# A change to a kernel

A Trainium2 kernel in Tile. Each change is traced through the code before it is run; then its result is given, and at the end why.

## The inputs

From the reference program:

~~~python
D_MODEL = 1024
BATCH = 1
SEQ = 256
DEPTH = 2
N_MIXERS = 2
HEAD_DIM = 64
NSA_HEADS = D_MODEL // HEAD_DIM
NSA_KV_GROUPS = 4
NSA_HEADS_PER_GROUP = NSA_HEADS // NSA_KV_GROUPS
CMP_BLOCK = 32
CMP_STRIDE = 16
CMP_HIDDEN = 256
SLC_BLOCK = 64
SLC_TOPK = 16
WINDOW = 512
Q_BLOCK = 128
N_BRANCHES = 3
NSA_Q_WIDTH = NSA_HEADS * HEAD_DIM
NSA_KV_WIDTH = NSA_KV_GROUPS * HEAD_DIM
NSA_PROJ = NSA_Q_WIDTH + 2 * N_BRANCHES * NSA_KV_WIDTH + N_BRANCHES * NSA_HEADS
ROPE_THETA = 500000.0
ROPE_DIM = HEAD_DIM // 4
RWKV_HEAD_SIZE = 64
RWKV_HEADS = D_MODEL // RWKV_HEAD_SIZE
DECAY_LORA = 64
AAA_LORA = 64
MV_LORA = 32
GATE_LORA = 160
D_FF = 4 * D_MODEL
N_NSA = (DEPTH + N_MIXERS - 1) // N_MIXERS
N_RWKV = DEPTH // N_MIXERS
N_VRES = max(N_RWKV - 1, 0)
NORM_EPS = 1e-5
GN_EPS = 64e-5
NEG_INF = -1e30
SEL_FORCE = 1e30
kernel_name = "nsa_rwkv7_hybrid_trunk"
~~~

The reference program's inputs, by name, type and shape:

~~~text
x: float32 [1, 256, 1024]
norm_mix: float32 [2, 1024]
norm_mlp: float32 [2, 1024]
norm_final: float32 [1024]
mlp_w1: float32 [2, 1024, 4096]
mlp_w2: float32 [2, 4096, 1024]
nsa_w_in: float32 [1, 1024, 2608]
nsa_cmp_pe_k: float32 [1, 32, 64]
nsa_cmp_w1_k: float32 [1, 2048, 256]
nsa_cmp_w2_k: float32 [1, 256, 64]
nsa_cmp_pe_v: float32 [1, 32, 64]
nsa_cmp_w1_v: float32 [1, 2048, 256]
nsa_cmp_w2_v: float32 [1, 256, 64]
nsa_w_out: float32 [1, 1024, 1024]
rwkv_x_mix: float32 [1, 6, 1024]
rwkv_w_rkv: float32 [1, 3, 1024, 1024]
rwkv_w0: float32 [1, 1024]
rwkv_w1: float32 [1, 1024, 64]
rwkv_w2: float32 [1, 64, 1024]
rwkv_a0: float32 [1, 1024]
rwkv_a1: float32 [1, 1024, 64]
rwkv_a2: float32 [1, 64, 1024]
rwkv_g1: float32 [1, 1024, 160]
rwkv_g2: float32 [1, 160, 1024]
rwkv_k_k: float32 [1, 1024]
rwkv_k_a: float32 [1, 1024]
rwkv_r_k: float32 [1, 1024]
rwkv_ln_w: float32 [1, 1024]
rwkv_ln_b: float32 [1, 1024]
rwkv_w_out: float32 [1, 1024, 1024]
rwkv_v0: float32 [0, 1024]
rwkv_v1: float32 [0, 1024, 32]
rwkv_v2: float32 [0, 32, 1024]
~~~

## The kernel

This version passes the check below. Parts that the changes do not touch are left out, as marked.

~~~python
from contextlib import ExitStack
import numpy as np
import concourse.bass as bass
import concourse.tile as tile
from concourse import mybir
from concourse._compat import with_exitstack
F32 = mybir.dt.float32
F32R = mybir.dt.float32r
AF = mybir.ActivationFunctionType
ALU = mybir.AluOpType
AX = mybir.AxisListType
PSUM = bass.MemoryType.PSUM
D = 1024
S = 256
NT = S // 128
KT = D // 128
DFF = 4 * D
H = 16
DH = 64
G = 4
NCMP = 15
EPS = 1e-5
GN_EPS = 64e-5
SCALE = DH ** -0.5
NEG = -1e30
KAPPA = -0.5 * float(np.exp(-0.5))
C = 64
NCH = S // C
(V_GN0, V_GM0, V_GN1, V_GM1, V_MR, V_MW, V_MK, V_MV, V_MA, V_MG,
 V_A0, V_KK, V_KA, V_RK) = range(14)
NV = 14
NSA_ORDER = ("K a0 h0 h1 l2 q0 q1 q2 q3 h2 G l3 T0 s0 a1 h3 s1 w0 H q4 q5 q6 q7 w1 "
             "C0 T1 s2 C1 s3 s4 P0 v0 v1 w2 P1 v2 s5 w3 s6 w4 v3 w5 v4 v5 w6 s7 v6 w7 v7").split()
LAG = 2
TAIL = 4
NF = DFF // 128
NPERM, NMID, NSLOT = 12, 18, 29
def _mlp_order():
    o, done = [], 0
    for f in range(NF):
        o.append((0, f))
        if f >= LAG and done < NF - TAIL:
            o.append((1, done))
            done += 1
    return o + [(1, f) for f in range(done, NF)]
# ... lines 46 to 83 left out
CONST, COFF = _consts()
def _chunk_b(w, k0, c0):
    return w[k0 * 128:(k0 + 2) * 128, c0:c0 + 512].reshape(2, 128, 512).transpose(1, 0, 2).reshape(128, 1024)
def _chunk_a(w, c0):
    return w[:, c0:c0 + 128].reshape(8, 128, 128).transpose(1, 0, 2).reshape(128, 1024)
def _head_order():
    return [(2 * gp + s) * 4 + hg for gp in range(2) for hg in range(4) for s in range(2)]
def _prepare(i):
    i = {k: np.asarray(v) for k, v in i.items()}
# ... lines 93 to 105 left out
    def mlp(l):
        w2s = i["mlp_w2"][l].reshape(NF, 128, D)
        for j, f in _mlp_order():
            ch.append(w2s[f] if j else _chunk_a(i["mlp_w1"][l], f * 128))
    mlp(0)
    rkv = i["rwkv_w_rkv"][0]
# ... lines 112 to 117 left out
    def ktile(w):
        return f(w.reshape(-1, 128, w.shape[1]).transpose(1, 0, 2).reshape(128, -1))
# ... lines 120 to 139 left out
_INS = ["wb", "x", "wg", "cw1k", "cw1v", "cw2", "vecs", "l1", "w2", "a2", "g2", "rows", "cst"]
@with_exitstack
def trunk(ctx: ExitStack, tc: tile.TileContext, wb, x_in, wg, cw1k, cw1v, cw2, vecs_in, l1, w2, a2, g2, rows,
          cst_in, out, stage=99, dbg=None):
    nc = tc.nc
    mm = nc.tensor.matmul
    act = nc.scalar.activation
    V = nc.vector
    P = nc.gpsimd
    cons = ctx.enter_context(tc.tile_pool(name="cons", bufs=1))
    wpool = ctx.enter_context(tc.tile_pool(name="wpool", bufs=1))
    ps = ctx.enter_context(tc.tile_pool(name="ps", bufs=4, space=PSUM))
    x = cons.tile([128, NT, D], F32, name="x")
    cst = cons.tile([128, CONST.shape[1]], F32, name="cst")
    vec = cons.tile([128, vecs_in.shape[1]], F32, name="vec")
    def load_x(t):
        for cb in range(2):
            nc.sync.dma_start(x[:, t, cb * 512:(cb + 1) * 512], x_in[:, t, cb * 512:(cb + 1) * 512])
# ... lines 158 to 160 left out
    def cc(name, **kw):
        o, n = COFF[name]
        a = cst[:, o:o + n]
        if kw:
            pat = kw.pop("pat")
            a = a.rearrange(pat, **kw)
        return a
    def vcol(v, k):
        return vec[:, v * KT + k:v * KT + k + 1]
    ident = cc("ident")
    neg_half = cons.tile([128, NT], F32, name="neg_half")
    P.memset(neg_half, -0.5)
    act(cons.tile([128, NT], F32, name="warm"), neg_half, AF.Copy)
    def pmm(shape, name):
        return ps.tile(shape, F32, tag="mm", name=name)
    def pacc(name, shape=(128, 512)):
        return ps.tile(list(shape), F32, tag="acc", name=name)
    wnext = [0]
    def wchunk(pattern=None, alloc=None, **dims):
        n = wnext[0]
        wnext[0] += 1
        st = wpool.tile([128, 1024], F32, tag="wst", bufs=4, name=f"wst{n}")
        nc.sync.dma_start(st, wb[n])
        alloc = alloc or (lambda tag: wpool.tile([128, 1024], F32R, tag=tag, bufs=5, name=f"{tag}{n}"))
        wh = alloc("wh")
        act(wh, st, AF.Copy)
        wl = alloc("wl")
        V.tensor_tensor(wl, st, wh.bitcast(F32), op=ALU.subtract)
        if pattern is None:
            return wh, wl
# ... lines 191 to 195 left out
    def big(shape, name, dt=F32, lim=NSLOT, hi=False):
        i = next((j for j in free if hi and j >= NMID), None) or next(j for j in free if j < lim)
        free.remove(i)
        t_ = (cons if i < NPERM else slot_pool[i < NMID]).tile(shape, dt, tag=f"s{i}", name=name)
        held[id(t_)] = (i, t_)
        return t_
    def done(*tiles):
        for t_ in tiles:
            if isinstance(t_, list):
                done(*t_)
            else:
                free.append(held.pop(id(t_))[0])
    def halves(name, dt=F32, n=S, lim=NSLOT, hi=False):
        return [big([128, 4, n], f"{name}{i}", dt, lim, hi) for i in range(2)]
    def kt(h, k, n=1):
        return h[k // 4][:, k % 4] if n == 1 else h[k // 4][:, k % 4:k % 4 + n]
    def mm3(o, lh, ll, rh, rl, first, last):
        mm(o, lh, rh, start=first, stop=False)
        mm(o, lh, rl, start=False, stop=False)
        return mm(o, ll, rh, start=False, stop=last)
    def mean_sq(name, pool, scr=None):
        ms = pool.tile([128, NT], F32, name=f"ms_{name}")
        if scr is None:
            scr = pool.tile([128, D], F32, tag="scr", bufs=1, name=f"scr_{name}")
        for t in range(NT):
            act(scr, x[:, t], AF.Square, accum_out=ms[:, t:t + 1])
        V.tensor_scalar(ms, ms, 1.0 / D, EPS, op0=ALU.mult, op1=ALU.add)
        return ms
    def rsqrt(ms, name, pool):
        r = pool.tile([128, ms.shape[1]], F32, name=f"rs_{name}")
        P.tensor_tensor(r, ms, neg_half[:, :ms.shape[1]], op=ALU.pow)
        return r
    last_split = [None, None]
    def after_split():
        es = ExitStack()
        for i_ in last_split:
            es.enter_context(tc.issue_after(i_.ins))
        return es
    def transposed_split(src, gv, h, l, t, name, cbs=(0, 1)):
        sl = slice(t * 128, (t + 1) * 128)
        for k in (4 * cb for cb in cbs):
            p = pmm([128, 4, 128], f"{name}p")
            for j in range(4):
                nc.tensor.transpose(p[:, j], src[:, t, (k + j) * 128:(k + j + 1) * 128], ident)
            for j in range(4):
                hh = kt(h, k + j)[:, sl]
                last_split[0] = act(hh, p[:, j], AF.Copy, scale=vcol(gv, k + j))
                last_split[1] = V.scalar_tensor_tensor(kt(l, k + j)[:, sl], p[:, j], vcol(gv, k + j), hh.bitcast(F32),
                                                       op0=ALU.mult, op1=ALU.subtract)
    def gemm_b(hT, lT, evac, ncols, ahead=None):
        for _ in gemm_parts(hT, lT, evac, ncols, ahead):
            pass
    def gemm_parts(hT, lT, evac, ncols, ahead=None):
        for cb in range(ncols // 512):
            acc = [pacc(f"acc{t}") for t in range(NT)]
            for kh in range(4):
                wh, wl = ahead.pop(0) if ahead else wchunk("p (k c) -> p k c", k=2)
                for t in range(NT):
                    for k in range(2):
# ... lines 255 to 262 left out
    def out_proj(hT, lT, name, after, tail=TAIL, hold=(), own=2):
# ... lines 264 to 266 left out
        def slot(tag):
            extra.append(big([128, 1024], f"{name}{tag}", F32R))
            return extra[-1]
        def part(kh, cb, t):
            if (kh, cb) not in wch:
                with ExitStack() as he:
                    for x_ in hold[min(len(wch), len(hold) - 1)] if hold else ():
                        he.enter_context(tc.issue_after(x_))
                    wch[kh, cb] = wchunk("p (k c) -> p k c", slot if len(wch) >= 8 - own else None, k=2)
            if (t, cb) not in acc:
                acc[t, cb] = pacc(f"{name}a{t}{cb}")
# ... lines 278 to 290 left out
        for t in range(NT):
            rest = sorted(od[-tail:], key=lambda o: (o[0] > 1 and o[1] + 1, o)) if t else od[-tail:]
            for i, (kh, cb) in enumerate(rest):
                part(kh, cb, t)
# ... lines 295 to 300 left out
    def mlp_input(gv, name):
        h, l = halves(f"{name}h", F32R, lim=NMID), halves(f"{name}l", F32R, lim=NMID)
        return (h, l), lambda t, cb: transposed_split(x, gv, h, l, t, name, (cb,))
    def mlp(hl, name, after, early=lambda: None):
        h, l = hl
        with tc.tile_pool(name=f"mlp{name}", bufs=1) as mp:
            r2 = mp.tile([128, NT], F32, name=f"r2{name}")
            acc = [[pacc(f"mo{t}{cb}") for cb in range(2)] for t in range(NT)]
            qq, w2 = {}, {}
            def second(f, t, cbs=(0, 1)):
                qh, ql = qq[f]
                if f not in w2:
                  with after_split() if f < 2 else ExitStack():
                    w2[f] = wchunk(alloc=(lambda tag: mp.tile([128, 1024], F32R, name=f"t{tag}{f}")) if f >= NF - TAIL else None)
                w2h, w2l = w2[f]
                sl = slice(t * 128, (t + 1) * 128)
                for cb in cbs:
                    cs = slice(cb * 512, (cb + 1) * 512)
                    m_ = mm3(acc[t][cb], qh[:, sl], ql[:, sl], w2h[:, cs], w2l[:, cs], f == 0, f == NF - 1)
                return m_
            for j, f in _mlp_order():
# ... lines 322 to 324 left out
                elif not j:
                    with after_split() if f in (2, 3) else ExitStack():
                        w1h, w1l = wchunk("p (k c) -> p k c", k=8)
                    pu = pmm([128, S], "mu")
                    for k in range(KT):
                        mm3(pu, w1h[:, k], w1l[:, k], kt(h, k), kt(l, k), k == 0, k == KT - 1)
                    r = mp.tile([128, S], F32, name="mr", bufs=3)
                    act(r, pu, AF.Relu)
                    q = mp.tile([128, S], F32, name="mq", bufs=3)
                    act(q, r, AF.Square)
                    qh = mp.tile([128, S], F32R, name="mqh", bufs=TAIL + 2)
                    act(qh, q, AF.Copy)
                    ql = mp.tile([128, S], F32R, name="mql", bufs=TAIL + 2)
# ... lines 338 to 348 left out
            for t in range(NT):
                for cbs in ((0,), (1,)) if t else ((0, 1),):
                    with tc.issue_after(m_.ins) if t else ExitStack():
                        for f in range(NF - TAIL, NF):
                            m_ = second(f, t, cbs)
# ... lines 354 to 357 left out
    def nsa():
        with ExitStack() as es:
            pool = es.enter_context(tc.tile_pool(name="nsa", bufs=1))
            kc = [big([128, 2 * G, 2, DH], f"kc{t}") for t in range(NT)]
            ks = pool.tile([128, NT, 512], F32, name="ks")
            kw = pool.tile([128, NT, 512], F32, name="kw")
            q = pool.tile([128, NT, D], F32, name="q")
            gate = pool.tile([128, NT, 3, H], F32, name="gate")
            cosd = cc("cosd", pat="p (t d) -> p t d", t=NT)
            sind = cc("sind", pat="p (t d) -> p t d", t=NT)
            def rope(a, t, n):
                v = a[:, :n * DH].rearrange("p (h d) -> p h d", d=DH)
                u1 = pool.tile([128, n, 16], F32, tag="rope1", bufs=2, name="rope1")
                u2 = pool.tile([128, n, 16], F32, tag="rope2", bufs=2, name="rope2")
                c_ = cosd[:, t][:, None, :].to_broadcast([128, n, 16])
                V.tensor_tensor(u1, v[:, :, :16], c_, op=ALU.mult)
                V.tensor_tensor(u2[:, :, :8], v[:, :, 8:16], sind[:, t, :8][:, None, :].to_broadcast([128, n, 8]), op=ALU.mult)
                V.tensor_tensor(u2[:, :, 8:], v[:, :, :8], sind[:, t, 8:][:, None, :].to_broadcast([128, n, 8]), op=ALU.mult)
                V.tensor_tensor(v[:, :, :16], u1, u2, op=ALU.add)
# ... lines 377 to 385 left out
            def evac(cb, t, p):
                if cb == 0:
                    act(kc[t], p.rearrange("p (h d) -> p h d", d=DH)[:, :, None, :].to_broadcast([128, 2 * G, 2, DH]),
                        AF.Copy, scale=rstd[:, t:t + 1])
                    rope(kc[t].rearrange("p h a d -> p (h a d)"), t, 2 * G)
                    return
                dst = (None, ks[:, t], kw[:, t], q[:, t, :512], q[:, t, 512:])[cb]
                act(dst, p, AF.Copy, scale=rstd[:, t:t + 1])
                if cb < 3:
                    rope(dst, t, G)
                else:
                    rope(dst, t, 8)
            hT, lT = (lambda k, sl: kt(h, k)[:, sl]), (lambda k, sl: kt(l, k)[:, sl])
            gemm_b(hT, lT, evac, 1024, ahead)
            ahead += [wchunk("p (k c) -> p k c", k=2) for _ in range(4)]
            wgt = pool.tile([128, KT, 48], F32, name="wgt")
            nc.sync.dma_start(wgt, wg.rearrange("p (k c) -> p k c", k=KT))
            wgh = pool.tile([128, KT, 48], F32R, name="wgh")
            act(wgh, wgt, AF.Copy)
            wgl = pool.tile([128, KT, 48], F32R, name="wgl")
            V.tensor_tensor(wgl, wgt, wgh.bitcast(F32), op=ALU.subtract)
            def gates():
                pg = pmm([128, S], "pg")
                for k in range(KT):
                    mm3(pg[:48], wgh[:, k], wgl[:, k], kt(h, k), kt(l, k), k == 0, k == KT - 1)
                gT = pool.tile([128, S], F32, name="gT")
                act(gT[:48], pg[:48], AF.Copy)
                pg = pmm([128, NT, 48], "pgT")
                for t in range(NT):
                    nc.tensor.transpose(pg[:, t], gT[:48, t * 128:(t + 1) * 128], ident[:48, :48])
                hr = pool.tile([128, NT], F32, name="hr")
                V.tensor_scalar(hr, rstd, 0.5, None, op0=ALU.mult)
                for t in range(NT):
                    act(gate[:, t].rearrange("p b h -> p (b h)"), pg[:, t], AF.Tanh, scale=hr[:, t:t + 1])
                V.tensor_scalar(gate, gate, 0.5, 0.5, op0=ALU.mult, op1=ALU.add)
            kcb = pool.tile([128, 2, 32], F32, name="kcb")
            vcr = pool.tile([128, 2, 2, DH], F32, name="vcr")
            P.memset(kcb, 0.0)
            cp = pool
            w2t = cp.tile([128, 2, 2, DH], F32, name="w2t")
            nc.sync.dma_start(w2t, cw2.rearrange("p (a k d) -> p a k d", a=2, k=2))
            w1t, flat = [[], []], []
            def load_w1(i):
                for a, w1d in enumerate((cw1k, cw1v)):
                    w1t[a].append(cp.tile([128, 4, 256], F32, tag="w1t", bufs=4, name=f"w1t{a}{i}"))
                    nc.sync.dma_start(w1t[a][i], w1d[:, i * 1024:(i + 1) * 1024].rearrange("p (m c) -> p m c", m=4))
            load_w1(0)
            load_w1(1)
            for a in range(2):
                src = big([128, G, S], f"src{a}")
                for g in range(0, G, 2):
                    p = pmm([128, 2, S], "srcp")
                    for j in range(2):
                        for t in range(NT):
                            nc.tensor.transpose(p[:, j, t * 128:(t + 1) * 128],
                                                kc[t][:, a * G + g + j].rearrange("p a d -> p (a d)"), ident)
                    act(src[:64, g:g + 2, :], p[:64], AF.Copy)
                    V.tensor_copy(src[64:, g:g + 2, :S - 1], p[64:, :, 1:])
                fl = big([128, 16, G, 16], f"flat{a}")
                P.memset(fl[:, :, :, NCMP:], 0.0)
                flat.append(fl)
                for g in range(G):
                    sv = src[:, g, :]
                    s_ap = bass.AP(tensor=sv.tensor, offset=sv.offset, ap=[sv.ap[0], [2, 16], [16, NCMP]])
                    pe_ = vec[:, NV * KT + 16 * a:NV * KT + 16 * a + 16]
                    V.tensor_tensor(fl[:, :, g, :NCMP], s_ap, pe_[:, :, None].to_broadcast([128, 16, NCMP]), op=ALU.add)
                done(src)
            done(kc)
            gemm_b(hT, lT, lambda cb, t, p: evac(cb + 2, t, p), 512, ahead)
            ph = []
            def hidden(ms_):
                if not ph:
                    ph.append(pmm([128, 256], "ph"))
                for m in ms_:
                    for a in range(2):
                        mm(ph[0][a * 64:a * 64 + 64], flat[a][:, m].rearrange("p g n -> p (g n)"), w1t[a][m // 4][:, m % 4],
                           start=m == 0, stop=m == 15)
            u = cp.tile([128, 256], F32, name="gu")
            y = cp.tile([128, 256], F32, name="gy")
            def gelu():
                act(u, ph[0], AF.Copy)
                V.tensor_tensor(y, u, u, op=ALU.mult)
                V.tensor_scalar(y, y, 0.044715, 1.0, op0=ALU.mult, op1=ALU.add)
                V.tensor_tensor(y, y, u, op=ALU.mult)
                act(y, y, AF.Tanh, scale=float(np.sqrt(2.0 / np.pi)))
                V.tensor_scalar(y, y, 0.5, 0.5, op0=ALU.mult, op1=ALU.add)
                V.tensor_tensor(y, y, u, op=ALU.mult)
            hids = cp.tile([128, 2, 2, G, 16], F32, name="hids")
            ind2 = cc("ind2")
            def blocks():
                pht = pmm([128, 2, 128], "pht")
                for j in range(2):
                    nc.tensor.transpose(pht[:, j], y[:, j * 128:(j + 1) * 128], ident)
                V.tensor_copy(hids.rearrange("p j a g n -> p j (a g n)"), pht)
                hid = [hids[:, :, a] for a in range(2)]
                pk = pmm([128, G, 16], "pk")
                for s in range(2):
                    for j in range(2):
                        mm(pk[s * 64:(s + 1) * 64].rearrange("p g n -> p (g n)"), w2t[:, 0, j], hid[0][:, j].rearrange("p g n -> p (g n)"), start=j == 0, stop=j == 1)
                for s in range(2):
                    V.tensor_copy(kcb[s * 64:(s + 1) * 64, :, s * 16:(s + 1) * 16],
                                  pk[s * 64:(s + 1) * 64].rearrange("p (a b) n -> p a b n", b=2)[:, :, s, :])
                for gp in range(2):
                    hr_ = cp.tile([128, 2, 4, 32], F32, name="hrep", bufs=2)
                    V.tensor_copy(hr_, hid[1][:, :, 2 * gp:2 * gp + 2, :].rearrange("p j a n -> p j (a n)")[:, :, None, :]
                                  .to_broadcast([128, 2, 4, 32]))
                    pv = pmm([128, DH], "pv")
                    for j in range(2):
                        mm(pv, hr_[:, j].rearrange("p h n -> p (h n)"), w2t[:, 1, j], start=j == 0, stop=j == 1)
                    for s in range(2):
                        V.tensor_scalar(vcr[:, gp, s], pv, ind2[:, s:s + 1], None, op0=ALU.mult)
            att = es.enter_context(tc.tile_pool(name="att", bufs=1))
            qT, kT = [], []
            def keys():
                for gp in range(2):
                    kT.append(big([128, 2, 2, S], f"kT{gp}"))
                    for s in range(2):
                        P.memset(kT[gp][(1 - s) * 64:(2 - s) * 64, s], 0.0)
                    p = pmm([128, 2, S], "kTp")
                    for b, kk in enumerate((ks, kw)):
                        for t in range(NT):
                            nc.tensor.transpose(p[:, b, t * 128:(t + 1) * 128], kk[:, t, gp * 128:(gp + 1) * 128], ident)
                    for s in range(2):
                        V.tensor_copy(kT[gp][s * 64:(s + 1) * 64, s], p[s * 64:(s + 1) * 64])
            def queries(i):
                qT.append(big([128, 4, S], f"qT{i}"))
                for k in range(4 * i, 4 * i + 4, 2):
                    p = pmm([128, 2, S], "qTp")
                    for j in range(2):
                        for t in range(NT):
                            nc.tensor.transpose(p[:, j, t * 128:(t + 1) * 128], q[:, t, (k + j) * 128:(k + j + 1) * 128], ident)
                    act(qT[i][:, k % 4:k % 4 + 2], p, AF.Copy)
            cm = cc("cmask")
            oh, ol = [], []
            def scores(pr):
                gp, hg = divmod(pr, 4)
                st = att.tile([128, 3, 2, 2, 2], F32, name="st", bufs=3)
                es_ = []
                S0s = pmm([128, 2, 2, 128], "S0")
                for s in range(2):
                    S0 = S0s[:, s]
                    mm(S0, qT[gp][:, hg, 0:128], kT[gp][:, s, :, :128], start=True, stop=True)
                    S1 = pmm([128, 2, S], "S1")
                    mm(S1, qT[gp][:, hg, 128:256], kT[gp][:, s], start=True, stop=True)
                    e0 = att.tile([128, 2, 128], F32, name="e0", bufs=5)
                    e1 = att.tile([128, 2, S], F32, name="e1", bufs=5)
                    for t, e, p, m in ((0, e0, S0, cm[:, 128:]), (1, e1, S1, cm)):
                        for b in range(2):
                            V.tensor_tensor_reduce(out=e[:, b], in0=p[:, b], in1=m, op0=ALU.add, op1=ALU.min, scale=-SCALE,
                                                   scalar=3.0e38, accum_out=st[:, 0, s, t, b:b + 1])
                    for t, e in ((0, e0), (1, e1)):
                        for b in range(2):
                            act(e[:, b], e[:, b], AF.Exp, scale=-1.0, bias=st[:, 0, s, t, b:b + 1],
                                accum_out=st[:, 1, s, t, b:b + 1])
                    es_.append((e0, e1))
                V.reciprocal(st[:, 2], st[:, 1])
                for s in range(2):
                    V.tensor_tensor(st[:, 2, s], st[:, 2, s], gate[:, :, 1:3, 2 * pr + s], op=ALU.mult)
                return st, es_
            def weigh(pr, st, es_):
                pt0 = []
                p1 = pacc("p1").rearrange("p (s b q) -> p s b q", s=2, b=2)
                for s in range(2):
                    e0, e1 = es_[s]
                    for t, e in ((0, e0), (1, e1)):
                        for b in range(2):
                            V.tensor_scalar(e[:, b], e[:, b], st[:, 2, s, t, b:b + 1], None, op0=ALU.mult)
                    p0 = pacc("p0").rearrange("p (b q) -> p b q", b=2)
                    for b in range(2):
                        nc.tensor.transpose(p0[:, b, :128], e0[:, b], ident)
                        nc.tensor.transpose(p0[:, b, 128:], e1[:, b, :128], ident)
                        nc.tensor.transpose(p1[:, s, b], e1[:, b, 128:], ident)
                    pt = att.tile([128, 2, S], F32, name="pt0", bufs=4)
                    act(pt, p0, AF.Copy)
                    pt0.append(pt)
                pt1 = att.tile([128, 2, 2, 128], F32, name="pt1", bufs=2)
                V.tensor_copy(pt1, p1)
                return pt0, pt1
            def values(pr, pt0, pt1):
                gp, hg = divmod(pr, 4)
                po = pacc("po")
                mm(po[:, :S], vcr[hg * 32:(hg + 1) * 32, gp].rearrange("p s d -> p (s d)"),
                   pcT[hg * 32:(hg + 1) * 32, gp, :], start=True, stop=False)
                for b, vv in enumerate((ks, kw)):
                    for s in range(2):
                        vs = slice(256 + (2 * gp + s) * DH, 256 + (2 * gp + s + 1) * DH)
                        mm(po[s * 64:(s + 1) * 64, :S], vv[:, 0, vs], pt0[s][:, b], start=False, stop=False)
                    for s in range(2):
                        vs = slice(256 + (2 * gp + s) * DH, 256 + (2 * gp + s + 1) * DH)
                        mm(po[s * 64:(s + 1) * 64, 128:S], vv[:, 1, vs], pt1[:, s, b], start=False, stop=b == 1)
                act(kt(oh, pr), po[:, :S], AF.Copy)
                V.tensor_tensor(kt(ol, pr), po[:, :S], kt(oh, pr).bitcast(F32), op=ALU.subtract)
            pcT = att.tile([128, 2, S], F32, name="pcT")
            cneg = cc("cneg", pat="p (t n) -> p t n", t=NT)
            cval = cc("cvalid", pat="p (t n) -> p t n", t=NT)
            ce = [None, None]
            def compressed_scores(gp):
                sc = pmm([128, NT, 8, 16], "sc")
                for t in range(NT):
                    for j in range(4):
                        mm(sc[:, t, 2 * j:2 * j + 2].rearrange("p a n -> p (a n)"), qT[gp][:, j, t * 128:(t + 1) * 128],
                           kcb[:, gp], start=True, stop=True)
                ce[gp] = att.tile([128, NT, 8, 16], F32, name=f"ce{gp}")
                for t in range(NT):
                    V.tensor_tensor(ce[gp][:, t], sc[:, t], cneg[:, t][:, None, :].to_broadcast([128, 8, 16]), op=ALU.add)
            def compressed(gp):
                e = ce[gp]
                st = att.tile([128, 2, NT, 8], F32, name=f"cst_{gp}")
                V.tensor_reduce(st[:, 0], e, axis=AX.X, op=ALU.max)
                V.tensor_tensor(e, e, st[:, 0][:, :, :, None].to_broadcast([128, NT, 8, 16]), op=ALU.subtract)
                act(e, e, AF.Exp, scale=SCALE)
                V.tensor_reduce(st[:, 1], e, axis=AX.X, op=ALU.add)
                V.reciprocal(st[:, 1], st[:, 1])
                V.tensor_tensor(st[:, 1], st[:, 1], gate[:, :, 0, gp * 8:gp * 8 + 8], op=ALU.mult)
                V.tensor_tensor(e, e, st[:, 1][:, :, :, None].to_broadcast([128, NT, 8, 16]), op=ALU.mult)
                for t in range(NT):
                    V.tensor_tensor(e[:, t], e[:, t], cval[:, t][:, None, :].to_broadcast([128, 8, 16]), op=ALU.mult)
                p = pacc("pcp", [128, NT, 128])
                for t in range(NT):
                    nc.tensor.transpose(p[:, t], e[:, t].rearrange("p h n -> p (h n)"), ident)
                V.tensor_copy(pcT[:, gp], p.rearrange("p t q -> p (t q)"))
            sc_, we_ = {}, {}
            for o in NSA_ORDER:
                i = int(o[1:] or 0)
                if o[0] == "q":
                    if i % 4 == 0:
                        part = gemm_parts(hT, lT, lambda cb, t, p, n=i // 4: evac(3 + n, t, p), 512, ahead)
                    next(part)
                    if i == 7:
                        done(h, l)
                elif o[0] == "a":
                    ahead += [wchunk("p (k c) -> p k c", k=2) for _ in range(4)]
                elif o[0] == "l":
                    load_w1(i)
                elif o[0] == "h":
                    hidden(range(4 * i, 4 * i + 4))
                    if i == 3:
                        done(flat)
                        gelu()
                elif o[0] == "H":
                    blocks()
                elif o[0] == "G":
                    gates()
                elif o[0] == "K":
                    keys()
                elif o[0] == "T":
                    queries(i)
                elif o[0] == "C":
                    compressed_scores(i)
                elif o[0] == "P":
                    compressed(i)
                elif o[0] == "s":
                    sc_[i] = scores(i)
                elif o[0] == "w":
                    we_[i] = weigh(i, *sc_.pop(i))
                elif o[0] == "v":
                    if not oh:
                        oh, ol = halves("oh", F32R), halves("ol", F32R)
                    values(i, *we_.pop(i))
            done(qT, kT)
            hl, after = mlp_input(V_GM0, "m0")
            for _ in out_proj(lambda k, sl: kt(oh, k)[:, sl], lambda k, sl: kt(ol, k)[:, sl], "no", after):
                pass
            done(oh, ol)
            return hl
    def rwkv_weights():
        l1a = big([128, KT, 2, 64], "l1a")
        nc.sync.dma_start(l1a.rearrange("p k v c -> p (k v c)"), l1[:, :KT * 128])
        g1 = [big([128, 4, 160], f"g1{i}") for i in range(2)]
        for i in range(2):
            nc.sync.dma_start(g1[i], l1[:, KT * 128 + i * 640:KT * 128 + (i + 1) * 640].rearrange("p (k c) -> p k c", k=4))
        m1a = big([128, KT, 2, 64], "m1a")
# ... lines 658 to 663 left out
    def rwkv_input(wts):
# ... lines 665 to 671 left out
        ms = cons.tile([128, NT, 2], F32, name="rms")
        rs = cons.tile([128, NT], F32, name="rrs")
# ... lines 674 to 676 left out
        def lora(t):
            sl, s1 = slice(t * 128, (t + 1) * 128), slice(t * 128 + 1, (t + 1) * 128 + 1)
            for k in range(KT):
                mm(lo["pl"][:, sl], l1a[:, k].rearrange("p v c -> p (v c)"), kt(hn, k)[:, s1], start=k == 0, stop=False)
                mm(lo["pl"][:, sl], m1a[:, k].rearrange("p v c -> p (v c)"), kt(dx, k)[:, sl], start=False, stop=k == KT - 1)
        def lora_g(t):
            sl, s1 = slice(t * 128, (t + 1) * 128), slice(t * 128 + 1, (t + 1) * 128 + 1)
            for k in range(KT):
                mm(lo["pg"][:, t], kt(hn, k)[:, s1], kt(g1, k), start=k == 0, stop=False)
                mm(lo["pg"][:, t], kt(dx, k)[:, sl], kt(m1g, k), start=False, stop=k == KT - 1)
        def after(t, cb_):
# ... lines 688 to 692 left out
            for cb in range(2):
                cs = slice(cb * 512, (cb + 1) * 512)
                act(xs[t][:, cs], x[:, t, cs], AF.Square, scale=1.0 / 32, accum_out=ms[:, t, cb:cb + 1])
            V.scalar_tensor_tensor(rs[:, t:t + 1], ms[:, t, 0:1], EPS, ms[:, t, 1:2], op0=ALU.add, op1=ALU.add)
            P.tensor_tensor(rs[:, t:t + 1], rs[:, t:t + 1], neg_half[:, 0:1], op=ALU.pow)
            act(xs[t][:, :512], x[:, t, :512], AF.Copy, scale=rs[:, t:t + 1])
            V.tensor_scalar(xs[t][:, 512:], x[:, t, 512:], rs[:, t:t + 1], None, op0=ALU.mult)
            o = t * 128
            for i in range(2):
                p = pmm([128, 4, 128], "hnp")
                for j in range(4):
                    nc.tensor.transpose(p[:, j], xs[t][:, (4 * i + j) * 128:(4 * i + j + 1) * 128], ident)
# ... lines 705 to 715 left out
    def mixed_split(hd, v, h, l, k, t=None):
        hn, dx = hd
        nk, sl = (2, slice(0, S)) if t is None else (4, slice(t * 128, (t + 1) * 128))
        n = sl.stop - sl.start
        xi = cons.tile([128, nk, n], F32, tag="xi", bufs=2, name="xi")
        for j in range(nk):
            V.scalar_tensor_tensor(xi[:, j], kt(dx, k + j)[:, sl], vcol(v, k + j), kt(hn, k + j)[:, sl.start + 1:sl.stop + 1],
                                   op0=ALU.mult, op1=ALU.add)
        hh, ll = kt(h, k, nk)[:, :, sl], kt(l, k, nk)[:, :, sl]
        act(hh, xi, AF.Copy)
        V.tensor_tensor(ll, xi, hh.bitcast(F32), op=ALU.subtract)
    def rwkv(inp):
        hn, dx, xkh, xkl, w2t, a2t, lo = inp
        with ExitStack() as es:
            pool = es.enter_context(tc.tile_pool(name="rw", bufs=1))
            sms = ExitStack()
            sm = sms.enter_context(tc.tile_pool(name="rw1", bufs=1))
            slot_pool[0] = pool
            free.extend(range(NMID, NSLOT))
            hk = pool.tile([128, 3, KT], F32, name="hk")
# ... lines 736 to 738 left out
            rki = pool.tile([128, KT, H], F32, name="rki")
# ... lines 740 to 744 left out
            def split(v, name):
                h, l = halves(name + "h", F32R), halves(name + "l", F32R)
                for k in range(0, KT, 2):
                    mixed_split((hn, dx), v, h, l, k)
                return h, l
            wa = sm.tile([128, 2, S], F32, name="wa")
# ... lines 751 to 755 left out
            for t in range(NT):
                for cb in range(2):
                    cs = slice(cb * 512, (cb + 1) * 512)
                    p = pacc("pz")
                    mm(p, wT[:, t * 128:(t + 1) * 128], w2t[:, cs], start=True, stop=True)
                    act(ld[t][:, cs], p, AF.Tanh, scale=0.5)
                    V.tensor_scalar(ld[t][:, cs], ld[t][:, cs], KAPPA, KAPPA, op0=ALU.mult, op1=ALU.add)
            done(w2t)
            gT = pool.tile([128, 2, S], F32, name="gT")
            gs = sm.tile([128, NT, 160], F32, tag="gs", bufs=1, name="gs")
# ... lines 766 to 773 left out
            def gemm_a(hT, lT, evac):
                for f in range(KT):
                    wh, wl = wchunk("p (k c) -> p k c", k=8)
                    p = pmm([128, S], "pa")
                    for k in range(KT):
                        mm3(p, wh[:, k], wl[:, k], kt(hT, k), kt(lT, k), k == 0, k == KT - 1)
                    evac(f, p)
# ... lines 781 to 786 left out
            AR = [big([128, 2, NCH, 2, C], f"AR{i}") for i in range(4)]
            BK = [big([128, 2, NCH, 2, C], f"BK{i}") for i in range(4)]
            kh = halves("kh")
            E = [big([128, 4, NCH, C + 1], f"E{i}") for i in range(2)]
            rr = halves("rr")
            rn = pool.tile([128, 32], F32, name="rn")
            rnB = pool.tile([128, 32], F32, name="rnB")
            F = pool.tile([128, NCH - 1, KT], F32, name="F")
            cen = cc("cen")
            par = cc("par")
            def rows_of(k):
                return slice(0, 64) if k < 4 else slice(64, 128)
            def four(a):
                return a.rearrange("p (c t) -> p c t", c=NCH)
            pn = pacc("pn", [128, NCH, 4, 2])
            def key_tile(k):
                kk, th1 = kt(kr, k), sm.tile([128, S], F32, tag="th1", bufs=2, name="th1")
                th = sm.tile([128, S], F32, tag="th", bufs=2, name="th")
                pa = pacc("pa2", [128, S])
                mm(pa, a2t[64:, k * 128:(k + 1) * 128], aT[64:], start=True, stop=True)
                act(th, pa, AF.Tanh, scale=0.5, bias=hk[:, 0, k:k + 1])
                pc = pacc("pc", [128, NT, 2, C + 1])
                for t in range(NT):
                    mm(pc[:, t].rearrange("p c t -> p (c t)"), ld[t][:, k * 128:(k + 1) * 128], cen, start=True, stop=True)
                e_ = kt(E, k)
                act(e_, pc.rearrange("p a c t -> p (a c) t"), AF.Exp)
                Ei = sm.tile([128, NCH, C + 1], F32, tag="Ei", bufs=2, name="Ei")
                act(Ei, pc.rearrange("p a c t -> p (a c) t"), AF.Exp, scale=-1.0)
                sq = sm.tile([128, S], F32, tag="sq", bufs=2, name="sq")
                act(sq, kk, AF.Square, scale=vcol(V_KK, k))
                for c in range(NCH):
                    mm(pn[rows_of(k), c, k % 4], sq[:, c * C:(c + 1) * C], par, start=True, stop=True)
                iB = k // 4
                bk, ar = BK[k // 2][:, k % 2], AR[k // 2][:, k % 2]
# ... lines 821 to 827 left out
            LB = big([128, 32, 32], "LB")
            LO = big([128, 32, 32], "LO")
            def low_blocks(k0):
                r0 = rows_of(k0).start
                for s in range(2):
                    rs = slice(s * 64, (s + 1) * 64)
                    p = pacc("pL", [128, NCH, 2, C])
                    for c in range(NCH):
                        for j in range(2):
                            mm(p[rows_of(k0), c, j], BK[k0 // 2][rs, j, c, k0 // 4], AR[k0 // 2][rs, j, c, 0], start=True, stop=True)
                    def out_(t_, r_):
                        return t_[r_].rearrange("p (c k s) t -> p c k s t", c=NCH, k=4)[:, :, k0 % 4:k0 % 4 + 2, s]
# ... lines 840 to 857 left out
            sm = es.enter_context(tc.tile_pool(name="rw2", bufs=1))
# ... lines 859 to 865 left out
            VS = [big([128, H, DH], f"VS{c}") for c in range(NCH)]
            def v_evac(cb, t, p):
                act(vt[t][:, cb * 512:(cb + 1) * 512], p, AF.Copy)
                for c in range(2):
                    nc.scalar.dma_start(VS[2 * t + c][rows_of(4 - 4 * cb), 8 * cb:8 * cb + 8].rearrange("p h d -> p (h d)"),
                                        vt[t][64 * c:64 * c + 64, cb * 512:(cb + 1) * 512])
                    P.memset(VS[2 * t + c][rows_of(4 * cb), 8 * cb:8 * cb + 8], 0.0)
# ... lines 873 to 875 left out
            def products(c, at_once=False):
                M = [big([128, KT, 2 * C], f"M{c}{i}", hi=True) for i in range(2)]
                def step(s, k0):
                    rs = slice(s * 64, (s + 1) * 64)
                    p = pacc("pM", [128, 4, 2 * C])
                    for j in range(4):
                        k = k0 + j
                        mm(p[:, j], BK[k // 2][rs, k % 2, c].rearrange("p a s -> p (a s)"),
                           AR[k // 2][rs, k % 2, c].rearrange("p a s -> p (a s)"), start=True, stop=True)
                    V.tensor_tensor(M[s][:, k0:k0 + 4], p, mmask[:, None, :].to_broadcast([128, 4, 2 * C]), op=ALU.mult)
                steps = [(lambda s=s, k0=k0: step(s, k0)) for k0 in range(0, KT, 4) for s in range(2)]
# ... lines 887 to 891 left out
            gw = [wpool.tile([128, 1024], F32, tag="wst", bufs=4, name=f"gw{i}") for i in range(2)]
            nc.sync.dma_start(gw[0], g2[:128])
            nc.sync.dma_start(gw[1][:32], g2[128:])
            def gate_gemm(t):
                sl = slice(t * 128, (t + 1) * 128)
                for cb in range(2):
                    cs = slice(cb * 512, (cb + 1) * 512)
                    p = pacc("pg2")
                    mm(p, gT[:, 0, sl], gw[0][:, cs], start=True, stop=False)
                    mm(p, gT[:32, 1, sl], gw[1][:32, cs], start=False, stop=True)
                    act(g[t][:, cs], p, AF.Copy)
            def key_rows(c):
                for k0 in range(0, KT, 4):
                    p = pacc("pKB", [128, 4, 128])
                    for j in range(4):
                        nc.tensor.transpose(p[:, j], BK[(k0 + j) // 2][:, j % 2, c].rearrange("p a s -> p (a s)"), ident)
                    act(KB[c][:, 2 * k0:2 * k0 + 8].rearrange("p h d -> p (h d)"), p.rearrange("p a b -> p (a b)"), AF.Copy)
            Ms = {0: products(0, True)[0]}
            gate_gemm(0)
            V.transpose(Lb.rearrange("p s t -> p t s"), LB.rearrange("p h t -> p t h"))
            V.tensor_tensor(Lb, Lb, rnB[:, None, :].to_broadcast([128, 32, 32]), op=ALU.mult)
            done(LB)
            KB = [big([128, H, DH], f"KB{c}") for c in range(2)]
            for i in range(31):
                n, m_ = i + 1, 31 - i
                for a in (slice(0, n // 2), slice(n // 2, n)) if n > 4 else (slice(0, n),):
                    sh = [128, a.stop - a.start, m_]
                    V.tensor_tensor(pd[:, a, :m_], Tb[:, a, i][:, :, None].to_broadcast(sh),
                                    Lb[:, i, n:][:, None, :].to_broadcast(sh), op=ALU.mult)
                for a in (slice(0, n // 2), slice(n // 2, n)) if n > 4 else (slice(0, n),):
                    V.tensor_tensor(Tb[:, a, n:], Tb[:, a, n:], pd[:, a, :m_], op=ALU.add)
            done(pd, Lb)
            KB.append(big([128, H, DH], "KB2"))
            TT = sm.tile([128, 32, C], F32, name="TT")
            V.transpose(T1.rearrange("p h s -> p s h"), Tb)
# ... lines 927 to 938 left out
            for r0, bl in jn:
                r1, r2 = slice(r0, r0 + 32), slice(r0 + 32, r0 + 64)
                pU = pmm([128, 16, 32], "pU")
                for j in range(bl.start, bl.stop):
                    mm(pU[r2, j - bl.start], LO[r1, j], T1[r1, j], start=True, stop=True)
                first = act(T1[r2, bl], pU[r2], AF.Copy)
            bon = pool.tile([128, NT, H], F32, name="bon")
            bonT = sm.tile([16, S], F32, name="bonT")
            pb = pacc("pb", [128, S])
            for i, (r0, bl) in enumerate(jn):
                r1, r2 = slice(r0, r0 + 32), slice(r0 + 32, r0 + 64)
                pT = pmm([128, 16, 32], "pT")
                for j in range(bl.start, bl.stop):
                    t_ = mm(pT[r1, j - bl.start], T1[r2, j], TT[r2, j, 32:], start=True, stop=True)
                V.tensor_copy(TT[r1, bl, 32:], pT[r1])
                with tc.issue_after(t_.ins):
# ... lines 955 to 963 left out
            def gates():
                rowt = [big([128, D], f"rowt{j}") for j in range(2)]
                for j in range(2):
                    nc.scalar.dma_start(rowt[j], bass.AP(tensor=rows.tensor, offset=rows.offset + (1 + j) * D, ap=[[0, 128], [1, D]]))
                for t in range(NT):
                    bg = vt[t].rearrange("p (h d) -> p h d", d=DH)
                    P.tensor_tensor(bg, bg, bon[:, t][:, :, None].to_broadcast([128, H, DH]), op=ALU.mult)
                    P.tensor_tensor(vt[t], vt[t], rowt[1], op=ALU.add)
                    P.tensor_tensor(vt[t], vt[t], g[t], op=ALU.mult)
                    P.tensor_tensor(g[t], g[t], rowt[0], op=ALU.mult)
                done(rowt)
            st = [big([128, 2, KT, DH], f"St{i}") for i in range(3)]
            St = st
            whole = big([128, 2, KT, DH], "whole")
            for t_ in (st[1], st[2], st[0]):
                P.memset(t_, 0.0)
            Zt = sm.tile([128, 4, 4, DH], F32, name="Zt")
            P.memset(Zt, 0.0)
            gst = sm.tile([128, NT, H], F32, name="gst")
# ... lines 983 to 985 left out
            def groups(c):
                for k0 in (0, 4):
                    for s in range(2):
                        yield (s, range(k0, k0 + 4), slice(k0, k0 + 4), slice(s * 64, (s + 1) * 64), rows_of(k0),
                               VS[c].rearrange("p (k s) d -> p k s d", s=2)[:, :, s], St[c % 3][:, s])
            def right_sides(c, M):
                for i, (s, kr_, ks_, rs, bs, vs, S0) in enumerate(groups(c)):
                    pz = pmm([128, 4, DH], "pZ")
                    for j, k in enumerate(kr_):
                        mm(pz[bs, j], M[s][:, k, :C], vs[:, k], start=True, stop=c == 0)
                        if c:
                            mm(pz[bs, j], AR[k // 2][:, k % 2, c, 0], S0[:, k], start=False, stop=True)
                    act(Zt[bs, i], pz[bs], AF.Copy)
            def solve(c):
                for i, (s, kr_, ks_, rs, bs, vs, S0) in enumerate(groups(c)):
                    pq = pmm([128, 4, DH], "pQ")
                    for j, k in enumerate(kr_):
                        mm(pq[bs, j], TT[:, c * 8 + 2 * (k % 4) + s], Zt[:, i, j], start=True, stop=True)
                    act(vs[bs, ks_], pq[bs], AF.Copy)
            def next_state(c):
                S0, S1 = St[c % 3], St[(c + 1) % 3]
                for k0 in (0, 4):
                    ks_ = slice(k0, k0 + 4)
                    pS = pmm([128, 4, DH], "pS")
                    if c:
                        mm(pS, ident, whole[:, c % 2, ks_], start=True, stop=False)
                    for s in range(2):
                        for j in range(4):
                            h = 2 * (k0 + j) + s
                            mm(pS[s * 64:s * 64 + 64, j], KB[c][:, h], VS[c][:, h], start=c == 0, stop=c == 0 or j == 3)
                    for s in range(2):
                        rs = slice(s * 64, s * 64 + 64)
                        st_done[c] = V.tensor_tensor(S1[rs, s, ks_], pS[rs], F[rs, c, ks_][:, :, None].to_broadcast([64, 4, DH]), op=ALU.mult)
                    if c < NCH - 2:
                        V.tensor_tensor(whole[:, (c + 1) % 2, ks_], pS, F[:, c, ks_][:, :, None].to_broadcast([128, 4, DH]), op=ALU.mult)
                done(KB[c])
            def output(c, M, y_):
                for s, kr_, ks_, rs, bs, vs, S0 in groups(c):
                    py = pacc("pY", [128, 4, DH])
                    yb = slice(64 * (c % 2), 64 * (c % 2) + 64)
                    for j, k in enumerate(kr_):
                        mm(py[yb, j], M[s][:, k, C:], vs[:, k], start=True, stop=c == 0)
                        if c:
                            mm(py[yb, j], AR[k // 2][:, k % 2, c, 1], S0[:, k], start=False, stop=True)
                    act(y_[yb].rearrange("p (k s d) -> p k s d", s=2, d=DH)[:, ks_, s], py[yb], AF.Copy)
                done(M, VS[c])
# ... lines 1032 to 1055 left out
            def more(c):
                Ms[c], steps = products(c)
                for f in steps:
                    f()
                if c == NCH - 1:
                    done(BK)
            def out_of(c):
                if c % 2 == 0:
                    y.append(big([128, D], f"y{c // 2}"))
                output(c, Ms[c], y[c // 2])
            for o in "Z0 M1 Q0 S0 Y0 Z1 Q1 M3 S1 M2 Y1 Z2 G Q2 S2 N0 Z3 Q3 Y2 Y3".split():
                if o[0] == "N":
                    oh, ol = halves("yTh", F32R, hi=True), halves("yTl", F32R, hi=True)
                    hl, after = mlp_input(V_GM1, "m1")
                    out = out_proj(lambda k, sl: kt(oh, k)[:, sl], lambda k, sl: kt(ol, k)[:, sl], "ro", after, tail=8, own=3, hold=[(first.ins,)] * 2 + [(first.ins, st_done[0].ins)])
                    next(out)
                    group_norm(0, y[0])
                elif o == "G":
                    gates()
                else:
                    c = int(o[1])
                    {"M": more, "Z": lambda c: right_sides(c, Ms[c]), "Q": solve, "S": next_state, "Y": out_of}[o[0]](c)
            done(AR, st, whole)
            next(out)
            group_norm(1, y[1])
# ... lines 1081 to 1085 left out
    def final():
        gf = big([128, D], "gf")
        P.dma_start(gf, bass.AP(tensor=rows.tensor, offset=rows.offset, ap=[[0, 128], [1, D]]))
        scr = big([128, D], "scrf")
        xg = [big([128, D], f"xg{t}") for t in range(NT)]
        ms = cons.tile([128, NT, 2], F32, name="fms")
        rs = cons.tile([128, NT], F32, name="frs")
        def after(t, cb):
            cs = slice(cb * 512, (cb + 1) * 512)
            act(scr[:, cs], x[:, t, cs], AF.Square, accum_out=ms[:, t, cb:cb + 1])
            V.tensor_tensor(xg[t][:, cs], x[:, t, cs], gf[:, cs], op=ALU.mult)
            r = rs[:, t:t + 1]
            if not cb:
                V.tensor_scalar(ms[:, t, 0:1], ms[:, t, 0:1], 1.0 / D, EPS, op0=ALU.mult, op1=ALU.add)
# ... lines 1100 to 1108 left out
    slot_pool[1] = ctx.enter_context(tc.tile_pool(name="mid", bufs=1))
    free.extend(range(NPERM, NMID))
    wts, got = [], []
    def then():
        r, after = rwkv_input(wts[0])
        got.append(r)
        return after
    if stage >= 3:
        mlp(hl, "0", then, lambda: wts.append(rwkv_weights()))
    if stage >= 4:
        hl = rwkv(got[0])
    if stage >= 9:
        mlp(hl, "1", final)
    else:
        if stage >= 5:
            mlp(hl, "1", lambda: lambda t, cb: None)
        for t in range(NT):
            nc.sync.dma_start(out[:, t], x[:, t])
_OUT = [128, NT, D]
def kernel(**inputs):
    import concourse.bacc as _bacc
    from concourse.bass_utils import run_bass_kernel_spmd as _run
    arrays = _prepare(inputs)
    nc = _bacc.Bacc("TRN2", target_bir_lowering=False, num_devices=1)
    args = [nc.dram_tensor(f"in_{n}_dram", arrays[n].shape, F32, kind="ExternalInput").ap() for n in _INS]
    out = nc.dram_tensor("out_0_dram", _OUT, F32, kind="ExternalOutput").ap()
    with tile.TileContext(nc, schedule_with_timeline_sim=True) as tc:
        trunk(tc, *args, out)
    r = _run(nc, [{f"in_{n}_dram": arrays[n] for n in _INS}], core_ids=[0])
    y = r.results[0]["out_0_dram"]
    return np.ascontiguousarray(y.transpose(1, 0, 2)).reshape(1, S, D)
~~~

## The check

Each version is built for the chip and then run in the instruction-level simulator with its race detector on. The run must end, and the outputs must be finite and agree with the reference within bounds. A version can fail by a data race, a semaphore race, a deadlock, NaN or inf, wrong values, a read of memory that it has not written, or a refusal by the build. The simulator fills memory that was never written with NaN and refuses most reads of bytes that still belong to an earlier tile. Tile gives a tile its slot at its first write; tiles of one tag take their slots in the order in which the code first writes them, while other ready work may be reordered; a deadlock over slots is found when the kernel is built.

## Change 1, to the kernel above

~~~diff
--- before.py
+++ after.py
@@ -498,15 +498,12 @@
             qT, kT = [], []
             def keys():
                 for gp in range(2):
-                    kT.append(big([128, 2, 2, S], f"kT{gp}"))
-                    for s in range(2):
-                        P.memset(kT[gp][(1 - s) * 64:(2 - s) * 64, s], 0.0)
+                    kT.append(big([128, 2, S], f"kT{gp}"))
                     p = pmm([128, 2, S], "kTp")
                     for b, kk in enumerate((ks, kw)):
                         for t in range(NT):
                             nc.tensor.transpose(p[:, b, t * 128:(t + 1) * 128], kk[:, t, gp * 128:(gp + 1) * 128], ident)
-                    for s in range(2):
-                        V.tensor_copy(kT[gp][s * 64:(s + 1) * 64, s], p[s * 64:(s + 1) * 64])
+                    V.tensor_copy(kT[gp], p)
             def queries(i):
                 qT.append(big([128, 4, S], f"qT{i}"))
                 for k in range(4 * i, 4 * i + 4, 2):
@@ -522,11 +519,15 @@
                 st = att.tile([128, 3, 2, 2, 2], F32, name="st", bufs=3)
                 es_ = []
                 S0s = pmm([128, 2, 2, 128], "S0")
+                S1s = [pmm([128, 2, S], "S1") for _ in range(2)]
+                for s, t in ((0, 0), (1, 1), (0, 1), (1, 0)):
+                    rs = slice(s * 64, (s + 1) * 64)
+                    if t:
+                        mm(S1s[s], qT[gp][rs, hg, 128:256], kT[gp][rs], start=True, stop=True)
+                    else:
+                        mm(S0s[:, s], qT[gp][rs, hg, 0:128], kT[gp][rs, :, :128], start=True, stop=True)
                 for s in range(2):
-                    S0 = S0s[:, s]
-                    mm(S0, qT[gp][:, hg, 0:128], kT[gp][:, s, :, :128], start=True, stop=True)
-                    S1 = pmm([128, 2, S], "S1")
-                    mm(S1, qT[gp][:, hg, 128:256], kT[gp][:, s], start=True, stop=True)
+                    S0, S1 = S0s[:, s], S1s[s]
                     e0 = att.tile([128, 2, 128], F32, name="e0", bufs=5)
                     e1 = att.tile([128, 2, S], F32, name="e1", bufs=5)
                     for t, e, p, m in ((0, e0, S0, cm[:, 128:]), (1, e1, S1, cm)):
@@ -549,7 +550,7 @@
                     e0, e1 = es_[s]
                     for t, e in ((0, e0), (1, e1)):
                         for b in range(2):
-                            V.tensor_scalar(e[:, b], e[:, b], st[:, 2, s, t, b:b + 1], None, op0=ALU.mult)
+                            P.tensor_scalar(e[:, b], e[:, b], st[:, 2, s, t, b:b + 1], None, op0=ALU.mult)
                     p0 = pacc("p0").rearrange("p (b q) -> p b q", b=2)
                     for b in range(2):
                         nc.tensor.transpose(p0[:, b, :128], e0[:, b], ident)
~~~

### Trace

1. The diff, in order.
   - `keys()`: `kT[gp]` shrinks from `[128, 2, 2, S]` (4 KiB per partition) to `[128, 2, S]` (2 KiB). The two `P.memset` calls go, and one `V.tensor_copy(kT[gp], p)` replaces two half copies.
   - `scores()`: both `S1` tiles (tag `mm`, 4 banks) are requested up front. Four matmuls run as (s,t) = (0,0), (1,1), (0,1), (1,0), each on 64 contraction rows `rs`.
   - `scores()`, second loop: `S0, S1 = S0s[:, s], S1s[s]`. The reads themselves are unchanged.
   - `weigh()`: the scaling of `e[:, b]` by `st` moves from `V` to `P`.

2. Are all bytes of `kT` written before they are read? `p` is `[128, 2, S]`, and its transposes cover b = 0, 1 and t = 0, 1, so all 512 columns on 128 partitions. The single copy fills the whole 2 KiB. Every printed read is in `scores`, as `kT[gp][rs]` and `kT[gp][rs, :, :128]`. No zero half is read any more, so the removed memsets leave no reader behind. Closed by `V.tensor_copy(kT[gp], p)`.

3. Is the arithmetic unchanged? Before, `kT[:, s]` held group s on rows `s*64:(s+1)*64` and zeros elsewhere, so the 128-row product equalled the product over `rs`. Now only `rs` is contracted. For s = 1, `qT[gp][64:128, hg, 0:128]` is `[64, 128]` and `kT[gp][64:128, :, :128]` is `[64, 2, 128]`, giving 256 columns into `S0s[:, 1]`. For t = 1 the moving operand has 512 columns and the output fills one 2 KiB bank. Both operands start at the same partition, 0 or 64. The values agree.

4. Do two `start=True` matmuls in the bank of `S0s` damage each other? The Trainium skill's PSUM page says that the first-matmul flag clears bits over the bank and not data. Each region gets one matmul with `stop=True`, so nothing accumulates after the clear. The data survives.

5. Is the Pool operation legal? `e0`, `e1` and `st` are all SBUF tiles in `att`, so GpSimd's lack of PSUM access is not touched. `p0`, `p1`, `pt` and `pt1` are still handled by ACT, PE and V. The scalar is `[128, 1]` F32 and the operation is a multiply. Each Pool core reads and writes its own partitions, so no core depends on another. `e` comes from ACT and `st[:, 2]` from V; Tile puts waits on both. No fault here.

6. Can the `mm` slots deadlock? One `scores` needs three of four banks: `S0s`, `S1s[1]`, `S1s[0]` in first-write order. The `tile()` calls ask in another order, but a slot is given at the first write. All releases come from V reductions, which need the four matmuls and an `e` slot. No PE write in the group waits on a read that itself needs a later `mm` tile. No cycle appears.

7. The 64-row matmuls now occupy two row tiles: rows 0–63 for s = 0 and rows 64–127 for s = 1. Call the matmuls m1 (`S0s[:, 0]`, low rows), m2 (`S1s[1]`, high), m3 (`S1s[0]`, low), m4 (`S0s[:, 1]`, high). m1 and m4 write one bank, on all four quadrants, from different row tiles. The skill's PSUM page says that such writes at the same time raise a collision or give wrong sums, and that software must keep them apart. Before the change all four used 128 rows, so no two could overlap.

8. Is m4 kept after m1 in the written order? m3 uses the same rows as m1, so it cannot stream until m1 has left them, and m4 starts after m3 because matmuls start in program order. m2 also holds the high rows for 512 columns while m1 takes 256. With PE order m1, m2, m3, m4 the two writes to `S0s` are separated.

9. Does anything hold that order in the schedule? No `issue_after` or manual dependency surrounds the four calls. m4 has no data dependency on m2 or m3; its inputs are `qT` and `kT`, and its output tile already has a slot once m1 is placed. m2 and m3 each need a fresh `mm` slot. Between two TensorE instructions in one bank Tile gives only queue order, which does not suffice across row tiles.

10. Slots by hand for `s3 s4`, adjacent in `NSA_ORDER`. `scores(3)` holds three banks until its V reductions finish, and one bank is left. If no other `mm` tile holds it, `scores(4)` gives that bank to `S0s`, and m1 is ready at once. m2 needs a second bank, and the first to return is `S1s[0]` of `scores(3)`, after V has reduced `S0s[:, 0]` and `S1s[0]`: four `tensor_tensor_reduce` calls. m3 needs yet another. m4 needs none.

11. So while m2 and m3 wait for slots, m4 is ready work and may be placed right behind m1. The first-write order of tag `mm` does not forbid this, because m4 is the second write of `S0s`. The order is then m1 (low rows), m4 (high rows), one bank, no semaphore between them. By the skill's TensorE page, different row groups run concurrently with starts about 4 ns apart, and m1 streams 256 columns. The overlap is a PSUM bank conflict. It rests on the scheduler's choice, so it is likely rather than certain.

12. Remaining places. V reads of `S0s[:, 0]` against m4 are two engines on one bank, which Tile serializes. `done(qT, kT)` still returns the slots. Left-out lines (`wchunk`, `gemm_parts`) do not touch the changed tiles.

13. Weighing. Values, initialization, Pool legality and slots close. The open fault is m1 against m4 in the bank of `S0s`: the written interleaving protects it, yet nothing binds the scheduler to that interleaving when `S1` slots are scarce. The forecast is a PSUM bank race, with a considerable chance that the order survives and the version passes.

Verdict before the run: it fails with a data race (chance of passing: 45 in 100).

### Result

The version failed with a data race.

~~~text
PsumBankConflict: PSUM bank conflict (core 0): PE WRITE(S0_668) and the earlier PE WRITE(S0_668) both use PSUM bank 0, partitions 0-31, and nothing orders them: the earlier instruction is PE instruction #299 and engine PE is only synchronized with PE instructions through #294. PSUM collision: two Tensor Engine matmuls from different row tiles (stationary operands at SBUF partitions 0 and 64, tiling mode 64x128) write the same PSUM bank quadrant (partitions 0-127 and 0-127) without ordering. The PE array runs different row tiles of one tiling mode concurrently; on trn2 this is NRT error 1004 (PSUM_COLLISION) at 4 or more fp32 columns per matmul and silently wrong sums at 1-2 columns.
Prior Instruction I-671 :  PE Matmult wait:S[Activation_49]>=57 out=[dt.float32@S0_668_set:[[512, 128], [1, 256]]] in=[dt.float32@kT0_484_set:[[512, 64], [256, 2], [1, 128]], dt.float32@qT0_654_set:[[1024, 64], [1, 128]]] start_tensor_calc=True stop_tensor_calc=True tile_size=(64, 128) tile_position=(0, 0) 
Current Instruction I-674 :  PE Matmult out=[dt.float32@S0_668_set+256:[[512, 128], [1, 256]]] in=[dt.float32@kT0_484_set+32768:[[512, 64], [256, 2], [1, 128]], dt.float32@qT0_654_set+65536:[[1024, 64], [1, 128]]] start_tensor_calc=True stop_tensor_calc=True tile_size=(64, 128) tile_position=(64, 0)  update:S[PE_49]+=4
~~~

## Trying a fix

Step 7 found it: I-671 is m1 (tile position (0, 0)) and I-674 is m4 ((64, 0), offset +256), both in `S0_668`, bank 0; PE #299 lies past the synchronized #294. Separate `S0` tiles per row tile cure this without serializing the halves.

~~~diff
--- before.py
+++ after.py
@@ -519,5 +519,5 @@
                 st = att.tile([128, 3, 2, 2, 2], F32, name="st", bufs=3)
                 es_ = []
-                S0s = pmm([128, 2, 2, 128], "S0")
+                S0s = [pmm([128, 2, 128], "S0") for _ in range(2)]
                 S1s = [pmm([128, 2, S], "S1") for _ in range(2)]
                 for s, t in ((0, 0), (1, 1), (0, 1), (1, 0)):
@@ -526,7 +526,7 @@
                         mm(S1s[s], qT[gp][rs, hg, 128:256], kT[gp][rs], start=True, stop=True)
                     else:
-                        mm(S0s[:, s], qT[gp][rs, hg, 0:128], kT[gp][rs, :, :128], start=True, stop=True)
+                        mm(S0s[s], qT[gp][rs, hg, 0:128], kT[gp][rs, :, :128], start=True, stop=True)
                 for s in range(2):
-                    S0, S1 = S0s[:, s], S1s[s]
+                    S0, S1 = S0s[s], S1s[s]
                     e0 = att.tile([128, 2, 128], F32, name="e0", bufs=5)
                     e1 = att.tile([128, 2, S], F32, name="e1", bufs=5)
~~~

Each bank now receives one score matmul; its next tenant waits for the V reads, which waited for that matmul. The cost is four `mm` banks instead of three. During `s0`, `ph` holds one bank until `h3`, but the V reads of s = 0 need only m1 and m3 and then free a bank for m4. In `s4` the sixth `e` tiles wait for `w2`, which uses no `mm` bank. A deadlock or a hidden Pool fault is the remaining risk, and looks small. Chance of passing: 86 in 100.

The patched version passed the check.

The run confirms that two separate `S0` tiles remove the conflict, and that the slots of tag `mm` and the Pool scaling pass the check; the patched version was not run on a chip. The patch cures the fault and adds no synchronization between row tiles beyond a wait for a free bank. It gives up one `mm` bank per `scores` call, so all four are in use where three were. The code shows no other place to mend.

## Why change 1 failed

The rule that decides the case comes from the Trainium skill's PSUM page: different row tiles must not write one bank and quadrant at the same time, and keeping them apart is left to software. Before the change, full 128-row operands kept all four matmuls in one row tile.

The hazard is real on trn2: the PSUM page measured error 1004 for such overlapping writes. Whether this pair overlaps on a chip was not run; the same-row matmul written between the two may separate them.

The trace in hindsight. The forecast was right, but its mechanism went too far: a slot shortage that reorders the matmuls is neither needed nor shown. Steps 7 and 9 decided it.

Step 11 goes wrong in "It rests on the scheduler's choice": the pair is unordered for the checker in the written order too. Step 13 goes wrong in "the written interleaving protects it": the checker asks for synchronization, and the interleaving supplies none. Step 8's "are separated" is unproved for a chip.

Steps 10 and 11 work `s3 s4`, whereas the reported pair reads `qT0` at offsets 0 and 65536 = 64 × 1024, so hg = 0 and the call is `scores(0)`. The patched version's pass settles, for the simulator, the doubts about values, `kT` initialization, Pool scaling and slots.

To carry over. When matmuls use operands in different row tiles of one tiling mode, such as 64 rows at partitions 0 and 64, check that their outputs never share a PSUM bank in the same 32-partition quadrant unless a synchronization orders them; interleaving in source order does not satisfy the checker.
